# A change to a kernel

A Trainium2 kernel in raw Bass. Each change is traced through the code before it is run; then its result is given, and at the end why.

## The inputs

From the reference program:

~~~python
D_MODEL = 1024
BATCH = 1
SEQ = 256
DEPTH = 1
N_MIXERS = 4
HEAD_DIM = 64
N_Q_HEADS = D_MODEL // HEAD_DIM
N_KV_HEADS = 4
GQA_GROUP = N_Q_HEADS // N_KV_HEADS
ATTN_Q_DIM = N_Q_HEADS * HEAD_DIM
ATTN_KV_DIM = N_KV_HEADS * HEAD_DIM
ATTN_IN_DIM = ATTN_Q_DIM + 2 * ATTN_KV_DIM
SWA_WINDOW = 128
SWA_BLOCK = 128
MOBA_BLOCK = 256
MOBA_TOP_K = 3
MOBA_Q_CHUNK = 64
GLA_HEADS = 4
GLA_KEY_DIM = D_MODEL // (2 * GLA_HEADS)
GLA_VAL_DIM = D_MODEL // GLA_HEADS
GLA_GATE_RANK = 16
GLA_GATE_TEMP = 16.0
GLA_IN_DIM = 2 * GLA_HEADS * GLA_KEY_DIM + 2 * GLA_HEADS * GLA_VAL_DIM + GLA_GATE_RANK
HGRN_EXPAND = 128
HGRN_HEADS = D_MODEL // HGRN_EXPAND
HGRN_KEY_DIM = HGRN_EXPAND
HGRN_VAL_DIM = D_MODEL // HGRN_HEADS
HGRN_IN_DIM = 4 * D_MODEL
LIN_CHUNK = 64
D_FF = ((8 * D_MODEL + 3 * 256 - 1) // (3 * 256)) * 256
RMS_EPS = 1e-6
DEPTH_2 = 2
N_EVEN = (DEPTH_2 + 1) // 2
N_ODD = DEPTH_2 // 2
A_WIDTH = D_MODEL // 2
A_HEADS = 4
A_HEAD_DIM = A_WIDTH // A_HEADS
C_NOPE = 64
def setup_inputs(seed=0):
    out = dict(first_inputs(seed))
    for name, value in second_inputs(seed + 1).items():
        if name != "x":
            out[name + "_2"] = value
    return out
def setup_inputs(seed=0):
    import zlib
    import numpy as np
    out = dict(_drawn_inputs(seed))
    spreads = {}
    factors = {'norm_mix': 3.932,
     'norm_ffn': 3.049,
     'ab_norm_2': 3.131,
     'ab_head_g_2': 8.0,
     'ab_v_g_2': 6.694,
     'ab_bs_2': 6.406,
     'c_norm_2': 8.0,
     'c_q_g_2': 8.0,
     'c_kv_g_2': 8.0,
     'ffn_norm_2': 2.67,
     'final_norm_2': 2.84}
    for name, (base, spread) in spreads.items():
        noise = np.random.default_rng([zlib.crc32(name.encode()), seed]).standard_normal(out[name].shape)
        drawn = base * np.exp(spread * noise) if base else spread * noise
        out[name] = __import__('jax').numpy.asarray(drawn.astype(out[name].dtype))
    for name, factor in factors.items():
        out[name] = (out[name] * factor).astype(out[name].dtype)
    return out
~~~

## The kernel

This version passes the check below. Parts that the changes do not touch are left out, as marked.

~~~python
import math
from contextlib import ExitStack
import concourse.bass as bass
from concourse import mybir
F32 = mybir.dt.float32
F32R = mybir.dt.float32r
I32 = mybir.dt.int32
ALU = mybir.AluOpType
ACT = mybir.ActivationFunctionType
AX = mybir.AxisListType.X
P = 128
SEQ = 256
NT = SEQ // P
DM = 1024
KT = DM // P
# ... lines 16 to 28 left out
CH, CN, CR, CV = 16, 64, 32, 64
CD = CN + CR
# ... lines 31 to 35 left out
SLOTS = 4
# ... lines 37 to 39 left out
        self.index, self.slot, self.use, self.prev, self.shape = index, slot, use, prev, shape
# ... lines 41 to 45 left out
    sched = {}
# ... lines 47 to 95 left out
def build(nc, t_in, out):
    sched, n_chunks = weight_schedule()
    order = [c for phase in sched.values() for c in phase]
    ctx = ExitStack()
    with ctx:
# ... lines 101 to 109 left out
        x_norm = sb("x_norm", [P, NT, DM])
        xT_hi = sb("xT_hi", [P, NT, KT, P], F32R)
        xT_lo = sb("xT_lo", [P, NT, KT, P], F32R)
# ... lines 113 to 117 left out
        ident = sb("ident", [P, P])
# ... lines 119 to 188 left out
        g4 = x_norm[0:AH, 0, :].rearrange("p (k t) -> p k t", k=4)
        g_am = x_norm[0:AH, 1, :].rearrange("p (k t) -> p k t", k=4)
        g_nM = x_norm[0:AH, 0, 0:2 * SEQ].rearrange("p (d t) -> p d t", d=2)
        used[0] = 0
        c_lat = take(P, NT, CIN)
        c_q = take(P, NT, CH * CD)
        c_k = take(P, NT, CH * CD)
        c_v = take(P, NT, CH * CV)
# ... lines 197 to 206 left out
        c_mx = take(P, CH, NT)
        c_nm = take(P, CH, NT)
        c_sum = take(P, NT, CH)
        c_rden = take(P, NT, CH)
        bank = [ctx.enter_context(nc.psum_tensor(f"bank{i}", [P, 512], F32)) for i in range(8)]
        S = {n: ctx.enter_context(nc.semaphore(n)) for n in (
            "hi_done lo_done mm_done acc_done x0_loaded x1_loaded sinks_loaded small_loaded ws_loaded pos_loaded "
            "gain_loaded cgain_loaded consts_ready dist_step "
            "resid_ready ssq_ready rstd_step rstd_ready xn_ready t_psum xTh_ready xTl_ready "
# ... lines 216 to 218 left out
            "swa_q_ready swa_k_ready swa_v_ready swa_scores swa_biased swa_nmax swa_probs swa_pt_psum "
            "swa_pt_ready swa_o_psum swa_o_ready swa_oT_psum swa_oh_ready swa_ol_ready "
            "g_raw_ready g4_loaded g_abs_ready g_ln_ready g_rows_ready g_cols_psum g_cols_ready g_em_ready "
# ... lines 222 to 228 stand in the diff
        loaded = [ctx.enter_context(nc.semaphore(f"slot{s}_loaded")) for s in range(SLOTS)]
        block = ctx.enter_context(nc.Block())
        ffn_phases = ("ffn2a", "ffn2b")
        AB_OUT_ORDER = (2, 3, 0, 1)
        ab_slot = (4, 5, 6, 7, 0, 1, 2, 3)
        AB_BANK = (4, 5, 0, 1, 6, 7, 2, 3, 0, 6, 7, 6, 7)
# ... lines 235 to 241 stand in the diff
        SWA_PT_BANK = ((2, 2, 2), (2, 2, 2), (2, 2, 2), (2, 0, 1))
        HALF_D = (slice(0, DM // 2), slice(DM // 2, DM))
        def half_turn(n, t, j):
            return 2 * turn[n, t] - 1 + j
        def kv_parts(i, n, t):
            src = bank[C_UKV_BANK[i][n][t]][:].rearrange("p (h e) -> p h e", e=CN + CV)
# ... lines 248 to 252 left out
        def _(sp):
            sp.dma_start(x_res[:, 0], t_in["x"][0, 0:P]).then_inc(S["x0_loaded"], 16)
            def load(ch, src, it=0, stride=0):
                if ch.prev is not None:
# ... lines 257 to 268 left out
            for i, ch in enumerate(sched["swa_out"]):
# ... lines 270 to 307 left out
            for i, ch in enumerate(sched["c_in"]):
                load(ch, cols(w, min(i * CW, CIN - CW), CW))
            for i, ch in enumerate(sched["c_uq"]):
                load(ch, cols(t_in["c_w_uq_2"][0], i * 512, 512))
            for i, ch in enumerate(sched["c_ukv"]):
                load(ch, cols(t_in["c_w_ukv_2"][0], i * DM, DM))
            w = by_rows(t_in["c_w_out_2"][0])
            for i, ch in enumerate(sched["c_out"]):
# ... lines 316 to 318 left out
            for t in range(NT):
                for j in range(2):
                    sp.wait_ge(S["xn_ready"], half_turn(7, t, j))
                    sp.dma_start(o[:, t, HALF_D[j]], x_norm[:, t, HALF_D[j]]).then_inc(S["out_stored"], 16)
# ... lines 323 to 326 left out
        def _(pool):
# ... lines 328 to 337 left out
            step(pool.memset(ident[:], 0.0))
            pool.affine_select(out=ident[:], in_=ident[:], compare_op=ALU.not_equal, fill=1.0, base=0,
# ... lines 340 to 385 left out
            def group_rstd(sumsq, ready, count=1, at=slice(0, 8)):
                pool.wait_ge(S[sumsq], count)
                step(pool.tensor_scalar(ab_ms[:, at], ab_ss[:, at], 1.0 / P, EPS, ALU.mult, ALU.add))
                pool.tensor_tensor(ab_rs[:, at], ab_ms[:, at], minus_half[:, at], ALU.pow).then_inc(S[ready], 1)
# ... lines 390 to 401 left out
            for t in range(NT):
                pool.wait_ge(S["c_ssq"], 2 * t + 2)
                for j, n in ((0, QL), (1, KVL)):
                    step(pool.tensor_scalar(c_ms[:, t, j:j + 1], c_ss[:, t, j:j + 1], 1.0 / n, EPS, ALU.mult, ALU.add))
                pool.tensor_tensor(c_rs[:, t], c_ms[:, t], minus_half[:, 0:2], ALU.pow).then_inc(S["c_rstd"], 1)
# ... lines 407 to 409 left out
        def _(act):
# ... lines 411 to 416 left out
            def high(ch, it=0, stride=0):
                act.wait_ge(loaded[ch.slot], 16 * (ch.use + 1) + it * (16 if stride else 0))
                if ch.prev is not None:
                    act.wait_ge(S["mm_done"], ch.prev + 1 + it * stride)
                act.activation(view(w_hi, ch), view(w_raw, ch), ACT.Copy).then_inc(S["hi_done"], 1)
            def high_upto(index):
                while split[0] < min(index, n_chunks):
                    high(order[split[0]])
                    split[0] += 1
# ... lines 426 to 450 left out
            def transposed_high(n, t):
                for half in range(2):
                    act.wait_ge(S["t_psum"], 4 * n + 2 * t + half + 1)
                    act.activation(xT_hi[:, t, 4 * half:4 * half + 4, :].rearrange("p k c -> p (k c)"),
                                   bank[2 * t + half][:], ACT.Copy).then_inc(S["xTh_ready"], 1)
            def enter(use, n, early, then):
                sum_squares(n, 0)
                sum_squares(n, 1)
                transposed_high(use, 0)
                high_upto(early)
                transposed_high(use, 1)
                high_upto(then)
# ... lines 463 to 470 left out
            act.wait_ge(S["mm_done"], c[0].index + 1)
            act.activation(swa_v.rearrange("p a b -> p (a b)"), bank[5][:], ACT.Copy).then_inc(S["swa_v_ready"], 1)
            high_upto(c[1].index + 1 + SLOTS)
            def queries(i):
                ch = c[2 + i]
                act.wait_ge(S["mm_done"], ch.index + 1)
                act.activation(swa_qT[:, 2 * i:2 * i + 2, :].rearrange("p a b -> p (a b)"), bank[(6, 7, 4, 5)[i]][:],
                               ACT.Copy, scale=HD ** -0.5).then_inc(S["swa_q_ready"], 1)
# ... lines 479 to 486 left out
            def swa_transposed(g):
                for u in range(3):
                    act.wait_ge(S["swa_pt_psum"], 3 * g + u + 1)
                    act.activation(swa_pT[:, g % 2, 4 * u:4 * u + 4, :].rearrange("p a b -> p (a b)"),
                                   bank[SWA_PT_BANK[g][u]][:], ACT.Copy).then_inc(S["swa_pt_ready"], 1)
                    if u == 0 and g >= 1:
                        swa_operand(g - 1)
            def swa_operand(g):
                act.wait_ge(S["swa_oT_psum"], g + 1)
                act.activation(xT_hi[:, :, 2 * g:2 * g + 2, :], bank[3][:].rearrange("p (t k c) -> p t k c", t=NT, k=2),
                               ACT.Copy).then_inc(S["swa_oh_ready"], 1)
# ... lines 498 to 519 left out
            def silu_gate(ch, i, it=0):
                act.wait_ge(S["mm_done"], ch.index + 1 + 3 * it)
                act.activation(ff_act[:], bank[0][:].rearrange("p (a b) -> p a b", a=2),
                               ACT.Silu).then_inc(S["ff1_sg"], 1)
            def hidden_high(i, it=0, buf=0):
                act.wait_ge(S["ff1_h"], i + 1 + it)
                act.activation(ff_hi[buf][:], ff_h[:], ACT.Copy).then_inc(S["ff1_hi"], 1)
            def first_hidden_high(transposed, count, ready):
                act.wait_ge(S[transposed], count)
                act.activation(ff_hi[0][:], bank[2][:].rearrange("p (a b) -> p a b", a=2), ACT.Copy).then_inc(S[ready], 1)
# ... lines 530 to 561 left out
            high_upto(c[0].index + SLOTS)
            for i in range(2):
                ch = c[i]
                act.wait_ge(S["mm_done"], ch.index + 1)
                for t in range(NT):
                    last = act.activation(ab_v1[:, t, 2 * i:2 * i + 2, 0:AD],
                                          bank[AB_BANK[i]][:, t * 256:t * 256 + 256].rearrange("p (a b) -> p a b", a=2), ACT.Copy)
                last.then_inc(S["v1_ready"], 1)
                high_upto(ch.index + 1 + SLOTS)
            act.wait_ge(S["small_loaded"], 64)
            act.wait_ge(S["mm_done"], c[2].index + 1)
# ... lines 573 to 578 left out
            high_upto(c[2].index + 1 + SLOTS)
            def pairs(i):
                return bank[AB_BANK[i]][:].rearrange("p (a b) -> p a b", a=2)
            for i in range(4):
                ch = c[3 + i]
                act.wait_ge(S["mm_done"], ch.index + 1)
                act.activation(ab_pad[:, 2 * i:2 * i + 2, 2:2 + SEQ], pairs(3 + i), ACT.Copy).then_inc(S["qk_padded"], 1)
                for f in range(2):
                    j = 8 * (CONV // 2) + 2 * i + f
                    last = act.activation(ab_cv[:, 2 * i + f], pairs(3 + i)[:, f], ACT.Copy, scale=pcols[:, j:j + 1])
                last.then_inc(S["conv_begun"], 1)
                high_upto(ch.index + 1 + SLOTS)
# ... lines 591 to 594 left out
            for i in range(2):
                ch = c[7 + i]
                act.wait_ge(S["mm_done"], ch.index + 1)
                act.activation(ab_vb[:, :, i * CW:(i + 1) * CW], pairs(7 + i), ACT.Gelu_apprx_tanh).then_inc(S["vb_ready"], 1)
                high_upto(ch.index + 1 + SLOTS)
            def gating_u(i):
                ch = c[9 + i]
                act.wait_ge(S["mm_done"], ch.index + 1)
                act.activation(ab_u[:, 2 * i:2 * i + 2, :], pairs(9 + i), ACT.Gelu_apprx_tanh).then_inc(S["u_ready"], 1)
            def output_gate(i):
                ch = c[11 + i]
                act.wait_ge(S["mm_done"], ch.index + 1)
# ... lines 607 to 614 left out
            def numerators(h):
                for d in range(2):
                    act.wait_ge(S["num_psum"], 2 * h + d + 1)
                    act.activation(ab_num[:, d, h], bank[4 + d][:, 0:2 * (AD + 1)].rearrange("p (t v) -> p t v", t=NT),
                                   ACT.Copy).then_inc(S["num_ready"], 1)
            def full_high(j):
                act.wait_ge(S["ab_full"], j + 1)
                k = ab_slot[j]
                act.activation(xT_hi[:, :, k, :], ab_cv[:, j, :].rearrange("p (t c) -> p t c", t=NT),
                               ACT.Copy).then_inc(S["ab_hi"], 1)
# ... lines 625 to 634 left out
            high_upto(c[9].index + 1 + SLOTS)
            numerators(1)
            decay_weights(3)
            high_upto(c[10].index + 1 + SLOTS)
# ... lines 639 to 644 left out
            high_upto(c[11].index + 1 + SLOTS)
            full_high(4)
            full_high(5)
            high_upto(c[12].index + 1 + SLOTS)
# ... lines 649 to 651 left out
            high_upto(o[0].index + 1 + SLOTS)
            high_upto(o[1].index + 1 + SLOTS)
            def relu_square(f, ch, i, buf, it=0):
                act.wait_ge(S["mm_done"], ch.index + 1 + 4 * it)
# ... lines 656 to 660 left out
            def squared_relu(f, after):
                c = sched[ffn_phases[f]]
                act.wait_ge(S["mm_done"], c[0].index + 1)
                act.activation(ff_act[:], bank[0][:].rearrange("p (a b) -> p a b", a=2), ACT.Relu).then_inc(S["ff2_relu"], 1)
                first_hidden_high("ff2_t", f + 1, "ff2_hi")
                high_upto(c[4].index + 1)
                relu_square(f, c[1], 1, 1)
                high_upto(c[5].index + 1)
# ... lines 669 to 680 left out
                high_upto(c[-2].index + 1)
                relu_square(f, c[-5], N2 - 2, 0)
                high_upto(c[-1].index + 2)
                relu_square(f, c[-3], N2 - 1, 1)
                high_upto(c[-1].index + 1 + after)
            c = sched["ffn2a"]
            enter(3, 4, 0, c[3].index + 1)
# ... lines 688 to 698 stand in the diff
                for j, a, b in ((0, 0, QL), (1, QL, QL + KVL)):
# ... lines 700 to 744 stand in the diff
            c = sched["ffn2b"]
            enter(6, 6, 0, c[3].index + 1)
            squared_relu(1, 0)
# ... lines 748 to 750 left out
        def _(dve):
# ... lines 752 to 757 left out
            def low(ch, it=0, stride=0):
                dve.wait_ge(S["hi_done"], ch.index + 1 + it * stride)
                dve.tensor_tensor(view(w_lo, ch), view(w_raw, ch), view(w_hi, ch).bitcast(F32),
                                  ALU.subtract).then_inc(S["lo_done"], 1)
            def low_upto(index):
                while split[0] < min(index, n_chunks):
                    low(order[split[0]])
                    split[0] += 1
# ... lines 766 to 771 left out
            def transposed_low(n, t):
                for half in range(2):
                    dve.wait_ge(S["xTh_ready"], 4 * n + 2 * t + half + 1)
                    k = slice(4 * half, 4 * half + 4)
                    dve.tensor_tensor(xT_lo[:, t, k, :].rearrange("p k c -> p (k c)"), bank[2 * t + half][:],
                                      xT_hi[:, t, k, :].rearrange("p k c -> p (k c)").bitcast(F32),
                                      ALU.subtract).then_inc(S["xTl_ready"], 1)
            def add_residual(n, t):
                for j, d in enumerate(HALF_D):
                    if (t, j) == (1, 1):
                        dve.wait_ge(S["mm_done"], sched[phase_of_norm[n]][-1].index + 1)
# ... lines 783 to 786 left out
            def enter(use, n, early, then):
                add_residual(n, 0)
                normalise(n, 0, x_norm)
                add_residual(n, 1)
                transposed_low(use, 0)
                normalise(n, 1, x_norm)
                low_upto(early)
                transposed_low(use, 1)
                low_upto(then)
# ... lines 796 to 814 left out
            normalise(0, 0, x_norm)
            low_upto(1)
            normalise(0, 1, x_norm)
            transposed_low(0, 0)
            low_upto(2)
            transposed_low(0, 1)
            low_upto(SLOTS)
            dve.wait_ge(S["mm_done"], c[1].index + 1)
            k_ps = bank[4][:].rearrange("p (f t) -> p f t", f=2)
            k_dst = swa_kT.rearrange("p (f r) t -> p f r t", r=2)
            for half in range(2):
                for dst in range(2):
                    last = dve.tensor_copy(k_dst[64 * dst:64 * dst + 64, :, half, :], k_ps[64 * half:64 * half + 64, :, :])
            last.then_inc(S["swa_k_ready"], 1)
            low_upto(c[1].index + 1 + SLOTS)
# ... lines 830 to 835 left out
            def swa_bias(g):
                hs = slice(4 * g, 4 * g + 4)
# ... lines 838 to 851 left out
                for t, (a, b) in enumerate(SWA_PARTS):
# ... lines 853 to 855 left out
            def swa_output(g):
                hs = slice(4 * g, 4 * g + 4)
# ... lines 858 to 860 left out
                for t in range(NT):
                    r = swa_rden[:, t, hs].unsqueeze(2).broadcast_to([P, 4, HD])
                    dve.tensor_tensor(x_norm[:, t, 256 * g:256 * g + 256].rearrange("p (h d) -> p h d", d=HD),
                                      bank[3][:, 256 * t:256 * t + 256].rearrange("p (h d) -> p h d", d=HD), r,
                                      ALU.mult).then_inc(S["swa_o_ready"], 1)
            def swa_operand(g):
                dve.wait_ge(S["swa_oh_ready"], g + 1)
                k = slice(2 * g, 2 * g + 2)
                dve.tensor_tensor(xT_lo[:, :, k, :], bank[3][:].rearrange("p (t k c) -> p t k c", t=NT, k=2),
                                  xT_hi[:, :, k, :].bitcast(F32), ALU.subtract).then_inc(S["swa_ol_ready"], 1)
# ... lines 871 to 888 left out
            def hidden(ch, i, it=0, buf=0):
                dve.wait_ge(S["ff1_sg"], i + 1 + it)
                dve.wait_ge(S["mm_done"], ch.index + 1 + 3 * it)
# ... lines 892 to 894 left out
                dve.tensor_tensor(ff_lo[buf][:], ff_h[:], ff_hi[buf][:].bitcast(F32), ALU.subtract).then_inc(S["ff1_lo"], 1)
            def first_hidden_low(high, count, ready):
                dve.wait_ge(S[high], count)
                dve.tensor_tensor(ff_lo[0][:], bank[2][:].rearrange("p (a b) -> p a b", a=2),
                                  ff_hi[0][:].bitcast(F32), ALU.subtract).then_inc(S[ready], 1)
            enter(1, 1, 0, c[3].index + 1)
            dve.wait_ge(S["ff1_sg"], 1)
            dve.wait_ge(S["mm_done"], c[1].index + 1)
# ... lines 903 to 976 left out
            low_upto(c[7].index + 1 + SLOTS)
            low_upto(c[8].index + 1 + SLOTS)
# ... lines 979 to 991 left out
            def full_low(j):
                dve.wait_ge(S["ab_hi"], j + 1)
                k = ab_slot[j]
                dve.tensor_tensor(xT_lo[:, :, k, :], ab_cv[:, j, :].rearrange("p (t c) -> p t c", t=NT),
                                  xT_hi[:, :, k, :].bitcast(F32), ALU.subtract).then_inc(S["ab_lo"], 1)
# ... lines 997 to 1015 left out
            low_upto(c[9].index + 1 + SLOTS)
            def sumsq_of_outputs(p):
                hs = slice(2 * p, 2 * p + 2)
# ... lines 1019 to 1039 left out
            def normalised_outputs(p):
                hs = slice(2 * p, 2 * p + 2)
# ... lines 1042 to 1054 left out
            low_upto(c[10].index + 1 + SLOTS)
# ... lines 1056 to 1060 left out
            low_upto(c[11].index + 1 + SLOTS)
# ... lines 1062 to 1065 left out
            low_upto(c[12].index + 1 + SLOTS)
# ... lines 1067 to 1069 left out
            low_upto(o[0].index + 1 + SLOTS)
            low_upto(o[1].index + 1 + SLOTS)
            enter(3, 4, 0, sched["ffn2a"][3].index + 1)
            def hidden2(f, i, buf, it=0):
# ... lines 1074 to 1077 left out
                dve.tensor_tensor(ff_lo[buf][:], ff_h[:], ff_hi[buf][:].bitcast(F32), ALU.subtract).then_inc(S["ff2_lo"], 1)
            def squared_relu(f, after):
# ... lines 1080 to 1083 left out
                low_upto(c[4].index + 1)
                hidden2(f, 1, 1)
                low_upto(c[5].index + 1)
# ... lines 1087 to 1096 left out
                low_upto(c[-2].index + 1)
                hidden2(f, N2 - 2, 0)
                low_upto(c[-1].index + 2)
                hidden2(f, N2 - 1, 1)
                low_upto(c[-1].index + 1 + after)
# ... lines 1102 to 1109 stand in the diff
                dve.wait_ge(S["c_rstd"], t + 1)
                for j, a, b in ((0, 0, QL), (1, QL, QL + KVL)):
                    dve.scalar_tensor_tensor(out=x_norm[:, t, a:b], in0=c_lat[:, t, a:b], scalar=c_rs[:, t, j:j + 1],
                                             in1=c_gain[:, a:b], op0=ALU.mult, op1=ALU.mult).then_inc(S["c_cn_ready"], 1)
            def latents_low(t):
                for half, n in ((0, 4), (1, 1)):
                    dve.wait_ge(S["c_xh"], 2 * t + half + 1)
                    k = slice(4 * half, 4 * half + n)
                    dve.tensor_tensor(xT_lo[:, t, k, :].rearrange("p k c -> p (k c)"), bank[2 * t + half][:, 0:n * P],
                                      xT_hi[:, t, k, :].rearrange("p k c -> p (k c)").bitcast(F32),
                                      ALU.subtract).then_inc(S["c_xl"], 1)
            def rope_key(t):
                x1, x2 = c_lat[:, t, QL + KVL:QL + KVL + HALF], c_lat[:, t, QL + KVL + HALF:CIN]
                dve.tensor_tensor(c_krt[:, 0, t], x1, cos[:, t], ALU.mult)
                dve.tensor_tensor(c_krt[:, 1, t], x2, sin[:, t], ALU.mult)
                dve.tensor_tensor(c_krt[:, 2, t], x1, sin[:, t], ALU.mult)
                step(dve.tensor_tensor(c_krt[:, 3, t], x2, cos[:, t], ALU.mult))
                dve.tensor_tensor(c_kr[:, t, 0:HALF], c_krt[:, 0, t], c_krt[:, 1, t], ALU.subtract)
# ... lines 1128 to 1148 stand in the diff
                cs = cos[:, t:t + 1, :].broadcast_to([P, CH, HALF])
                sn = sin[:, t:t + 1, :].broadcast_to([P, CH, HALF])
                tmp = [c_tmp[:, i].rearrange("p (h e) -> p h e", e=HALF) for i in range(4)]
                dve.tensor_tensor(tmp[0], x1, cs, ALU.mult)
                dve.tensor_tensor(tmp[1], x2, sn, ALU.mult)
                dve.tensor_tensor(tmp[2], x1, sn, ALU.mult)
                step(dve.tensor_tensor(tmp[3], x2, cs, ALU.mult))
                dve.tensor_tensor(x1, tmp[0], tmp[1], ALU.subtract)
                ins = dve.tensor_tensor(x2, tmp[2], tmp[3], ALU.add)
                if t == 0:
# ... lines 1159 to 1175 stand in the diff
            def mla_max(h):
# ... lines 1177 to 1182 stand in the diff
                step(dve.reciprocal(c_rden[:, :, hs], c_sum[:, :, hs]))
                for t in range(NT):
                    r = c_rden[:, t, hs].unsqueeze(2).broadcast_to([P, 8, CV])
                    dve.tensor_tensor(x_norm[:, t, 512 * half:512 * half + 512].rearrange("p (h d) -> p h d", d=CV),
                                      bank[6 + t][:].rearrange("p (h d) -> p h d", d=CV), r, ALU.mult).then_inc(S["c_o_ready"], 1)
            for h in range(CH + 1):
                if h < CH:
# ... lines 1190 to 1200 stand in the diff
            enter(6, 6, 0, sched["ffn2b"][3].index + 1)
            squared_relu(1, 0)
            for t in range(NT):
                add_residual(7, t)
                normalise(7, t, x_norm)
        @block.tensor
        def _(pe):
            def product(out, sh, sl, mh, ml, first, last):
                pe.matmul(out, sh, mh, start=first, stop=False)
# ... lines 1210 to 1213 left out
            def feature_major(ch, dst, between=None):
                hi, lo = view(w_hi, ch), view(w_lo, ch)
                n = ch.shape[1]
                for f in range(max(1, n // P)):
# ... lines 1218 to 1221 left out
                    for k in range(KT):
                        last = product(o, hi[:, k, f * w:(f + 1) * w], lo[:, k, f * w:(f + 1) * w],
                                       xT_hi[:, :, k, :], xT_lo[:, :, k, :], k == 0, k == KT - 1)
                last.then_inc(S["mm_done"], 1)
            def token_major(ch, dst, kts=KT, k0=0, ts=(0, 1), tile0=None):
                hi, lo = view(w_hi, ch), view(w_lo, ch)
                for t in ts:
                    for k in range(kts):
                        last = product(dst[t], xT_hi[:, t, k0 + k, :], xT_lo[:, t, k0 + k, :], hi[:, k, :], lo[:, k, :],
# ... lines 1231 to 1233 left out
                    if t == NT - 1:
                        last.then_inc(S["mm_done"], 1)
            def accumulate(ch, stat_hi, stat_lo, first=False, end=False, ts=(0, 1), phase_end=False):
                hi, lo = view(w_hi, ch), view(w_lo, ch)
                for t in ts:
                    for j in range(2):
                        for k in range(2):
                            last = product(bank[4 + 2 * t + j][:], stat_hi(t, k), stat_lo(t, k),
                                           hi[:, k, 512 * j:512 * j + 512], lo[:, k, 512 * j:512 * j + 512],
                                           first and k == 0, end and k == 1)
                        if phase_end and (t, j) != (1, 1):
                            last.then_inc(S["acc_done"], 1)
                    if t == NT - 1:
                        last.then_inc(S["mm_done"], 1)
            def operand_out(ch, i, **more):
                arrived(ch)
                accumulate(ch, lambda t, k: xT_hi[:, t, 2 * i + k, :], lambda t, k: xT_lo[:, t, 2 * i + k, :], **more)
            def transpose_tile(t, n=None):
                for half in range(2):
                    if n is not None:
                        pe.wait_ge(S["xn_ready"], half_turn(n, t, half))
                    for k in range(4):
                        kk = 4 * half + k
# ... lines 1257 to 1263 stand in the diff
                    visits[0](0)
                transpose_tile(1, n)
                for visit in visits[1:]:
# ... lines 1267 to 1272 stand in the diff
                feature_major(ch, dst, **more)
            def hidden_transposes(ready, count, done):
                def blocks():
                    pe.wait_ge(S[ready], count)
                    for k in range(2):
                        for t in range(NT):
                            at = (NT * k + t) * P
                            last = pe.transpose(bank[2][:, at:at + P], ff_h[:, t, k * P:(k + 1) * P], ident[:])
# ... lines 1281 to 1284 left out
            def by_tile(ch, dst, **more):
                def visit(t):
                    if t == 0:
                        arrived(ch)
                    token_major(ch, dst, ts=(t,), **more)
                return visit
            pe.wait_ge(S["consts_ready"], 1)
            c = sched["swa_in"]
            enter(0, 0, [by_tile(c[0], halves(5))])
# ... lines 1294 to 1304 left out
            pe.transpose(bank[0][:, 0:48], prows, ident[0:48, 0:48]).then_inc(S["params_psum"], 1)
            pe.wait_ge(S["ws_loaded"], 32)
            for g in range(BG):
                last = pe.transpose(bank[1][:, g * P:(g + 1) * P], ws[:, g, :], ident[:])
# ... lines 1309 to 1312 left out
            def swa_scores(h):
# ... lines 1314 to 1316 left out
                at = slice(64 * (h % 2), 64 * (h % 2) + 64)
# ... lines 1318 to 1322 left out
            def swa_transposes(g, u):
# ... lines 1324 to 1328 left out
                for b in range(4):
                    j, part = (4 * u + b) // 3, (4 * u + b) % 3
                    last = pe.transpose(bank[SWA_PT_BANK[g][u]][:, b * P:(b + 1) * P],
                                        swa_s[:, g % 2, j, 1 + part * P:1 + (part + 1) * P], ident[:])
# ... lines 1333 to 1353 left out
            def swa_operand(g):
                pe.wait_ge(S["swa_o_ready"], 2 * (g + 1))
                for t in range(NT):
                    for k in range(2):
                        at = (2 * t + k) * P
                        kk = 2 * g + k
                        last = pe.transpose(bank[3][:, at:at + P], x_norm[:, t, kk * P:(kk + 1) * P], ident[:])
# ... lines 1361 to 1372 left out
            operand_out(o[0], 0, first=True)
            scores_and_transposes(2)
            swa_values(2)
            operand_out(o[1], 1)
            scores_and_transposes(3)
            swa_values(3)
            operand_out(o[2], 2, ts=(0,))
            swa_operand(3)
            pe.wait_ge(S["swa_ol_ready"], 4)
            operand_out(o[3], 3, ts=(0,), end=True, phase_end=True)
            operand_out(o[2], 2, ts=(1,))
            operand_out(o[3], 3, ts=(1,), end=True, phase_end=True)
# ... lines 1385 to 1394 left out
            enter(1, 1, [by_tile(c[0], halves(0)), by_tile(c[1], halves(1))])
            gate(c[2], 1, between=hidden_transposes("ff1_h", 1, "ff1_t"))
            down(c[3], 0, first=True)
# ... lines 1398 to 1419 left out
            enter(2, 3, [by_tile(c[i], halves(AB_BANK[i])) for i in range(2)])
            for i in range(2, 9):
# ... lines 1422 to 1424 left out
                if i == 8:
                    pe.wait_ge(S["g_rows_ready"], 1)
                    pe.wait_ge(S["qk_padded"], 1)
                    for t in range(NT):
                        for k in range(4):
                            at = 16 * t + 4 * k
                            last = pe.transpose(bank[1][:, at:at + 4], g_am[:, k, t * P:(t + 1) * P], ident[0:AH, 0:AH])
# ... lines 1432 to 1451 left out
            def summed(h):
                pe.wait_ge(S["w_ready"], h + 1)
                for d in range(2):
# ... lines 1455 to 1461 left out
                    for t, srcs in blocks:
                        for m, (s, at) in enumerate(srcs):
# ... lines 1464 to 1492 left out
            def outputs_T(p):
                pe.wait_ge(S["hn_ready"], p + 1)
                for h in (2 * p, 2 * p + 1):
                    for t in range(NT):
                        at = (h % 2) * SEQ + t * P
                        last = pe.transpose(bank[2 + p][:, at:at + P], ab_sq[:, 2 * h + t, :], ident[:])
# ... lines 1499 to 1506 left out
            operand_out(o[0], AB_OUT_ORDER[0], first=True)
            operand_out(o[1], AB_OUT_ORDER[1], ts=(0,))
            outputs_T(1)
            operand_out(o[1], AB_OUT_ORDER[1], ts=(1,))
            pe.wait_ge(S["ab_lo"], 8)
            for t in range(NT):
                operand_out(o[2], AB_OUT_ORDER[2], ts=(t,))
                operand_out(o[3], AB_OUT_ORDER[3], ts=(t,), end=True, phase_end=True)
# ... lines 1515 to 1522 left out
            def squared_relu(f, use, n):
                c = sched[ffn_phases[f]]
                enter(use, n, [by_tile(c[0], halves(0))])
                whole(c[1], bank[1], between=hidden_transposes("ff2_h", N2 * f + 1, "ff2_t"))
                down2(f, c[2], 0, 0, first=True)
# ... lines 1528 to 1535 left out
                for t in range(NT):
                    down2(f, c[-2], N2 - 2, 0, ts=(t,))
                    down2(f, c[-1], N2 - 1, 1, ts=(t,), end=True, phase_end=True)
            squared_relu(0, 3, 4)
            c = sched["c_in"]
            visits = []
            for i, ch in enumerate(c):
# ... lines 1543 to 1549 stand in the diff
                    for k in range(n):
# ... lines 1551 to 1556 stand in the diff
                token_major(ch, [bank[b][:] for b in C_UQ_BANK[i]], QL // P, ts=(t,), tile0="c_uq0_done")
            def keys_values(i, t):
                ch = sched["c_ukv"][i]
                arrived(ch)
                hi, lo = view(w_hi, ch), view(w_lo, ch)
                for n in range(2):
                    for k in range(2):
                        last = product(bank[C_UKV_BANK[i][n][t]][:], xT_hi[:, t, 3 + k, :], xT_lo[:, t, 3 + k, :],
# ... lines 1565 to 1590 stand in the diff
                for i, src in enumerate((c_q, c_k)):
                    for t in range(NT):
                        at = (2 * i + t) * P
                        last = pe.transpose(b[0:CD, at:at + P], src[:, t, h * CD:(h + 1) * CD], ident[:])
                last.then_inc(S["c_qkT_psum"], 1)
            def mla_scores(h):
# ... lines 1597 to 1600 left out
                qk = c_qkT[0:CD, h % 2]
                for t in range(NT):
                    last = pe.matmul(b[:, t * SEQ:(t + 1) * SEQ], qk[:, t, :], qk[:, 2:4, :].rearrange("p a b -> p (a b)"),
                                     start=True, stop=True)
# ... lines 1605 to 1610 stand in the diff
                        at = (2 * t + k) * P
                        last = pe.transpose(b[:, at:at + P], c_p[:, h % 2, t, k * P:(k + 1) * P], ident[:])
                last.then_inc(S["c_pt_psum"], 1)
            def mla_values(h):
                pe.wait_ge(S["c_pt_ready"], h + 1)
                if h == 8:
                    pe.wait_ge(S["c_o_ready"], 2)
                o = slice((h % 8) * CV, (h % 8) * CV + CV)
                for t in range(NT):
                    for k in range(2):
# ... lines 1621 to 1642 stand in the diff
            squared_relu(1, 6, 6)
INPUTS = ("x", "norm_mix", "norm_ffn", "swa_w_in", "swa_sinks", "swa_w_out", "ffn_w_gate_up", "ffn_w_down",
          "final_norm", "positions_2", "ab_norm_2", "ab_w_in_2", "ab_conv_2", "ab_gate_b_2", "ab_head_g_2",
          "ab_v_g_2", "ab_ws_2", "ab_bs_2", "ab_w_out_2", "c_norm_2", "c_w_in_2", "c_q_g_2", "c_kv_g_2",
# ... lines 1647 to 1661 left out
~~~

## The check

Each version is built for the chip and then run in the instruction-level simulator with its race detector on. The run must end, and the outputs must be finite and agree with the reference within bounds. A version can fail by a data race, a semaphore race, a deadlock, NaN or inf, wrong values, a read of memory that it has not written, or a refusal by the build. The simulator fills memory that was never written with NaN and refuses most reads of bytes that still belong to an earlier tile.

## Change 1, to the kernel above

~~~diff
--- before.py
+++ after.py
@@ -222,7 +222,7 @@
             "qk_padded conv_begun conv_ready qk_ready v1_ready u_ready vb_ready sig_ready "
             "vb_sumsq vb_rstd vn_ready sp_psum sp_read nM_psum e_exp e_ready st_psum w_ready num_psum num_ready "
             "h_sumsq h_rstd hn_ready hT_psum ab_full ab_hi ab_lo pads_ready "
-            "c_in0_done c_uq0_done c_lat_ready c_ssq c_rstd c_cn_ready c_t_psum c_xh c_xl c_q_ready c_q1_ready c_kv_ready c_rope_ready "
+            "c_in0_done c_uq0_done c_lat_ready c_ssq c_rstd c_cn_ready c_t_psum c_xh c_xl c_q_ready c_q1_ready c_kv0_ready c_kv1_ready c_rope_ready "
             "c_qkT_psum c_qkT_ready c_scores c_nmax c_probs c_pt_psum c_pt_ready c_o_psum c_o_ready "
             "out_stored"
         ).split()}
@@ -235,7 +235,7 @@
         phase_of_norm = {1: "swa_out", 2: "ffn1", 4: "ab_out", 5: "ffn2a", 6: "c_out", 7: "ffn2b"}
         additions = {n: i for i, n in enumerate(phase_of_norm)}
         C_UQ_BANK = ((4, 5), (6, 7), (0, 1))
-        C_UKV_BANK = (((4, 2), (6, 3)), ((5, 0), (7, 1)))
+        C_UKV_BANK = (((4, 2), (6, 3)), ((5, 4), (7, 6)))
         norm_order = ([(n, t) for n in (0, 1) for t in range(NT)] + [(2, 0), (3, 0), (2, 1), (3, 1)]
                       + [(n, t) for n in (4, 5, 6, 7) for t in range(NT)])
         turn = {nt: i + 1 for i, nt in enumerate(norm_order)}
@@ -688,11 +688,11 @@
             squared_relu(0, 2)
             c = sched["c_in"]
             enter(4, 5, c[2].index + 1, c[0].index + SLOTS)
-            for t in range(NT):
+            def latents_in(t):
                 if t == 0:
                     act.wait_ge(S["c_in0_done"], 1)
                 else:
-                    act.wait_ge(S["mm_done"], c[2].index + 1)
+                    act.wait_ge(S["mm_done"], sched["c_in"][2].index + 1)
                 act.activation(c_lat[:, t, 0:512], bank[4 + 2 * t][:], ACT.Copy).then_inc(S["c_lat_ready"], 1)
                 act.activation(c_lat[:, t, 512:CIN], bank[5 + 2 * t][:, 3 * CW - CIN:CW], ACT.Copy).then_inc(S["c_lat_ready"], 1)
                 act.wait_ge(S["c_lat_ready"], 2 * t + 2)
@@ -700,45 +700,58 @@
                     if j or t:
                         act.wait_ge(S["c_ssq"], 2 * t + j)
                     act.activation(x_norm[:, t, a:b], c_lat[:, t, a:b], ACT.Square, accum_out=c_ss[:, t, j:j + 1]).then_inc(S["c_ssq"], 1)
-            high_upto(c[0].index + 1 + SLOTS)
-            high_upto(c[1].index + 1 + SLOTS)
-            q = sched["c_uq"]
-            for t in range(NT):
+            def latents_high(t):
                 for half, n in ((0, 4), (1, 1)):
                     act.wait_ge(S["c_t_psum"], 2 * t + half + 1)
                     act.activation(xT_hi[:, t, 4 * half:4 * half + n, :].rearrange("p k c -> p (k c)"),
                                    bank[2 * t + half][:, 0:n * P], ACT.Copy).then_inc(S["c_xh"], 1)
-                if t == 0:
-                    high_upto(c[2].index + 1 + SLOTS)
-                    for i in range(3):
-                        act.wait_ge(S["c_uq0_done"], i + 1)
-                        act.activation(c_q[:, 0, i * 512:(i + 1) * 512], bank[C_UQ_BANK[i][0]][:],
-                                       ACT.Copy).then_inc(S["c_q_ready"], 1)
-            for i in range(3):
-                high_upto(q[i].index + 1 + SLOTS)
-            c = sched["c_ukv"]
-            for i, ch in enumerate(c):
-                act.wait_ge(S["mm_done"], ch.index + 1)
+            def queries(i):
+                act.wait_ge(S["c_uq0_done"], i + 1)
+                act.activation(c_q[:, 0, i * 512:(i + 1) * 512], bank[C_UQ_BANK[i][0]][:],
+                               ACT.Copy).then_inc(S["c_q_ready"], 1)
+            def keys_values(i):
+                act.wait_ge(S["mm_done"], sched["c_ukv"][i].index + 1)
                 for n in range(2):
                     for src, dst in kv_parts(i, n, 0):
                         last = act.activation(dst, src, ACT.Copy)
-                last.then_inc(S["c_kv_ready"], 1)
-                high_upto(ch.index + 1 + SLOTS)
+                last.then_inc(S["c_kv0_ready"], 1)
+            q = sched["c_uq"]
+            latents_in(0)
+            high_upto(c[0].index + 1 + SLOTS)
+            high_upto(c[1].index + 1 + SLOTS)
+            latents_high(0)
+            latents_in(1)
+            queries(0)
+            queries(1)
+            high_upto(c[2].index + 1 + SLOTS)
+            queries(2)
+            latents_high(1)
+            high_upto(q[0].index + 1 + SLOTS)
+            keys_values(0)
+            keys_values(1)
             def mla_probabilities(h):
                 act.wait_ge(S["c_nmax"], h + 1)
                 for t in range(NT):
                     act.activation(c_p[:, h % 2, t], bank[2 + h % 2][:, t * SEQ:(t + 1) * SEQ], ACT.Exp, scale=CD ** -0.5,
                                    bias=c_nm[:, h, t:t + 1], accum_out=c_sum[:, t, h:h + 1]).then_inc(S["c_probs"], 1)
+            def output_high(half):
+                for t in range(NT):
+                    act.wait_ge(S["t_psum"], 4 * 5 + 2 * half + t + 1)
+                    act.activation(xT_hi[:, t, 4 * half:4 * half + 4, :].rearrange("p k c -> p (k c)"),
+                                   bank[2 * half + t][:], ACT.Copy).then_inc(S["xTh_ready"], 1)
             def mla_transposed_p(h):
                 act.wait_ge(S["c_pt_psum"], h + 1)
                 act.activation(c_pT[:, h % 2].rearrange("p a b -> p (a b)"), bank[4 + h % 2][:], ACT.Copy).then_inc(S["c_pt_ready"], 1)
             for h in range(CH + 1):
                 if h < CH:
                     mla_probabilities(h)
+                if h == CH:
+                    output_high(0)
                 if h >= 1:
                     mla_transposed_p(h - 1)
-            transposed_high(5, 0)
-            transposed_high(5, 1)
+                if h in (2, 4, 6, 8):
+                    high_upto(sched["c_out"][h // 2 - 1].index + 1)
+            output_high(1)
             c = sched["c_out"]
             for ch in c[:2]:
                 high_upto(ch.index + 1 + SLOTS)
@@ -1102,8 +1115,6 @@
             squared_relu(0, 2)
             c = sched["c_in"]
             enter(4, 5, c[2].index + 1, c[0].index + SLOTS)
-            low_upto(c[0].index + 1 + SLOTS)
-            low_upto(c[1].index + 1 + SLOTS)
             dve.wait_ge(S["rope_ready"], 1)
             dve.wait_ge(S["cgain_loaded"], 32)
             def latents(t):
@@ -1128,21 +1139,6 @@
                 step(dve.tensor_tensor(c_kr[:, t, HALF:CR], c_krt[:, 2, t], c_krt[:, 3, t], ALU.add))
                 kr_all = c_k[:, t].rearrange("p (h e) -> p h e", e=CD)[:, :, CN:CD]
                 step(dve.tensor_copy(kr_all, c_kr[:, t:t + 1, :].broadcast_to([P, CH, CR])))
-            latents(0)
-            latents_low(0)
-            latents(1)
-            low_upto(c[2].index + 1 + SLOTS)
-            latents_low(1)
-            rope_key(0)
-            rope_key(1)
-            c = sched["c_uq"]
-            for i, ch in enumerate(c):
-                dve.wait_ge(S["mm_done"], ch.index + 1)
-                t = 1
-                dve.tensor_copy(c_q[:, t, i * 512:(i + 1) * 512], bank[C_UQ_BANK[i][t]][:]).then_inc(S["c_q1_ready"], 1)
-                low_upto(ch.index + 1 + SLOTS)
-            dve.wait_ge(S["c_q_ready"], 3)
-            dve.wait_ge(S["c_q1_ready"], 3)
             def rope_q(t):
                 q = c_q[:, t].rearrange("p (h e) -> p h e", e=CD)
                 x1, x2 = q[:, :, CN:CN + HALF], q[:, :, CN + HALF:CD]
@@ -1159,17 +1155,35 @@
                     step(ins)
                 else:
                     ins.then_inc(S["c_rope_ready"], 1)
-            def values(i, ch):
-                dve.wait_ge(S["mm_done"], ch.index + 1)
+            def queries(i):
+                dve.wait_ge(S["mm_done"], sched["c_uq"][i].index + 1)
+                dve.tensor_copy(c_q[:, 1, i * 512:(i + 1) * 512], bank[C_UQ_BANK[i][1]][:]).then_inc(S["c_q1_ready"], 1)
+            def keys_values(i):
+                dve.wait_ge(S["mm_done"], sched["c_ukv"][i].index + 1)
                 for n in range(2):
                     for src, dst in kv_parts(i, n, 1):
                         last = dve.tensor_copy(dst, src)
-                last.then_inc(S["c_kv_ready"], 1)
-                low_upto(ch.index + 1 + SLOTS)
+                last.then_inc(S["c_kv1_ready"], 1)
+            q = sched["c_uq"]
+            latents(0)
+            low_upto(c[0].index + 1 + SLOTS)
+            latents_low(0)
+            low_upto(c[1].index + 1 + SLOTS)
+            latents(1)
+            rope_key(0)
+            low_upto(c[2].index + 1 + SLOTS)
+            latents_low(1)
+            rope_key(1)
+            dve.wait_ge(S["c_q_ready"], 3)
             rope_q(0)
-            values(0, sched["c_ukv"][0])
+            queries(0)
+            low_upto(q[0].index + 1 + SLOTS)
+            queries(1)
+            queries(2)
+            dve.wait_ge(S["c_q1_ready"], 3)
             rope_q(1)
-            values(1, sched["c_ukv"][1])
+            keys_values(0)
+            keys_values(1)
             def mla_qk(h):
                 dve.wait_ge(S["c_qkT_psum"], h + 1)
                 dve.tensor_copy(c_qkT[0:CD, h % 2].rearrange("p a b -> p (a b)"), bank[h % 2][0:CD, :]).then_inc(S["c_qkT_ready"], 1)
@@ -1177,6 +1191,13 @@
                 dve.wait_ge(S["c_scores"], h + 1)
                 step(dve.tensor_reduce(c_mx[:, h], bank[2 + h % 2][:].rearrange("p (t k) -> p t k", t=NT), axis=AX, op=ALU.max))
                 dve.tensor_scalar(c_nm[:, h], c_mx[:, h], -(CD ** -0.5), None, ALU.mult).then_inc(S["c_nmax"], 1)
+            def output_low(half):
+                for t in range(NT):
+                    dve.wait_ge(S["xTh_ready"], 4 * 5 + 2 * half + t + 1)
+                    k = slice(4 * half, 4 * half + 4)
+                    dve.tensor_tensor(xT_lo[:, t, k, :].rearrange("p k c -> p (k c)"), bank[2 * half + t][:],
+                                      xT_hi[:, t, k, :].rearrange("p k c -> p (k c)").bitcast(F32),
+                                      ALU.subtract).then_inc(S["xTl_ready"], 1)
             def mla_output(half):
                 dve.wait_ge(S["c_o_psum"], 8 * half + 8)
                 hs = slice(8 * half, 8 * half + 8)
@@ -1190,11 +1211,13 @@
                     mla_qk(h)
                 if h >= 1:
                     mla_max(h - 1)
+                if h in (4, 6, 8, 10):
+                    low_upto(sched["c_out"][h // 2 - 2].index + 1)
                 if h == 10:
                     mla_output(0)
+            output_low(0)
             mla_output(1)
-            transposed_low(5, 0)
-            transposed_low(5, 1)
+            output_low(1)
             c = sched["c_out"]
             low_upto(c[0].index + 1 + SLOTS)
             low_upto(c[1].index + 1 + SLOTS)
@@ -1257,7 +1280,7 @@
                         last = pe.transpose(bank[2 * t + half][:, k * P:(k + 1) * P],
                                             x_norm[:, t, kk * P:(kk + 1) * P], ident[:])
                     last.then_inc(S["t_psum"], 1)
-            def enter(use, n, visits=()):
+            def enter(use, n, visits=(), before_last=None):
                 transpose_tile(0, n)
                 if visits:
                     pe.wait_ge(S["xTl_ready"], 4 * use + 2)
@@ -1267,6 +1290,8 @@
                     visit(0)
                 pe.wait_ge(S["xTl_ready"], 4 * use + 4)
                 for visit in visits:
+                    if before_last and visit is visits[-1]:
+                        before_last()
                     visit(1)
             def whole(ch, dst, **more):
                 arrived(ch)
@@ -1543,7 +1568,6 @@
                 n = ch.shape[1]
                 dst = [bank[4 + 2 * t + i // 2][:, (i % 2) * CW:(i % 2) * CW + n] for t in range(NT)]
                 visits.append(by_tile(ch, dst, tile0="c_in0_done" if i == 2 else None))
-            enter(4, 5, visits)
             def latents(t):
                 pe.wait_ge(S["c_cn_ready"], 2 * t + 2)
                 for half, n in ((0, 4), (1, 1)):
@@ -1551,6 +1575,7 @@
                         kk = 4 * half + k
                         last = pe.transpose(bank[2 * t + half][:, k * P:(k + 1) * P], x_norm[:, t, kk * P:(kk + 1) * P], ident[:])
                     last.then_inc(S["c_t_psum"], 1)
+            enter(4, 5, visits, before_last=lambda: latents(0))
             def queries(i, t):
                 ch = sched["c_uq"][i]
                 arrived(ch)
@@ -1565,26 +1590,29 @@
                                        hi[:, k, 512 * n:512 * n + 512], lo[:, k, 512 * n:512 * n + 512], k == 0, k == 1)
                 if t == NT - 1:
                     last.then_inc(S["mm_done"], 1)
-            latents(0)
             pe.wait_ge(S["c_xl"], 2)
+            queries(0, 0)
             pe.wait_ge(S["c_lat_ready"], 4)
-            queries(0, 0)
             queries(1, 0)
+            queries(2, 0)
             latents(1)
-            queries(2, 0)
             pe.wait_ge(S["c_q_ready"], 2)
+            keys_values(0, 0)
             pe.wait_ge(S["c_xl"], 4)
-            keys_values(0, 0)
             for i in range(3):
                 queries(i, 1)
             keys_values(0, 1)
-            for ready in ("c_q_ready", "c_q1_ready"):
-                pe.wait_ge(S[ready], 3)
+            pe.wait_ge(S["c_q1_ready"], 2)
             keys_values(1, 0)
+            pe.wait_ge(S["c_kv0_ready"], 1)
             keys_values(1, 1)
-            pe.wait_ge(S["c_kv_ready"], 4)
-            pe.wait_ge(S["c_rope_ready"], 1)
             def mla_qk(h):
+                if h == 0:
+                    pe.wait_ge(S["c_q_ready"], 3)
+                    pe.wait_ge(S["c_rope_ready"], 1)
+                if h in (0, CH // 2):
+                    pe.wait_ge(S["c_kv0_ready"], 2 * h // CH + 1)
+                    pe.wait_ge(S["c_kv1_ready"], 2 * h // CH + 1)
                 if h >= 2:
                     pe.wait_ge(S["c_qkT_ready"], h - 1)
                 b = bank[h % 2]
@@ -1605,6 +1633,9 @@
                 last.then_inc(S["c_scores"], 1)
             def mla_pT(h):
                 pe.wait_ge(S["c_probs"], 2 * (h + 1))
+                if h == 0:
+                    pe.wait_ge(S["c_kv0_ready"], 2)
+                    pe.wait_ge(S["c_kv1_ready"], 2)
                 b = bank[4 + h % 2]
                 for t in range(NT):
                     for k in range(2):
@@ -1621,22 +1652,33 @@
                         last = pe.matmul(bank[6 + t][:, o], c_pT[:, h % 2, 2 * t + k, :], c_v[:, k, h * CV:(h + 1) * CV],
                                          start=k == 0, stop=k == 1)
                 last.then_inc(S["c_o_psum"], 1)
+            def output_T(half):
+                pe.wait_ge(S["c_o_ready"], 2 * (half + 1))
+                for t in range(NT):
+                    for k in range(4):
+                        kk = 4 * half + k
+                        last = pe.transpose(bank[2 * half + t][:, k * P:(k + 1) * P],
+                                            x_norm[:, t, kk * P:(kk + 1) * P], ident[:])
+                    last.then_inc(S["t_psum"], 1)
             for r in range(CH + 3):
                 if r < CH:
                     mla_qk(r)
                 if 0 <= r - 1 < CH:
                     mla_scores(r - 1)
+                if r == CH:
+                    output_T(0)
                 if 0 <= r - 2 < CH:
                     mla_pT(r - 2)
                 if 0 <= r - 3 < CH:
                     mla_values(r - 3)
-            pe.wait_ge(S["c_o_ready"], 4)
-            for t in range(NT):
-                transpose_tile(t)
+            o = sched["c_out"]
+            pe.wait_ge(S["xTl_ready"], 4 * 5 + 2)
+            operand_out(o[0], 0, first=True, ts=(0,))
+            output_T(1)
+            operand_out(o[1], 1, ts=(0,))
+            operand_out(o[0], 0, first=True, ts=(1,))
+            operand_out(o[1], 1, ts=(1,))
             pe.wait_ge(S["xTl_ready"], 4 * 5 + 4)
-            o = sched["c_out"]
-            operand_out(o[0], 0, first=True)
-            operand_out(o[1], 1)
             for t in range(NT):
                 operand_out(o[2], 2, ts=(t,))
                 operand_out(o[3], 3, ts=(t,), end=True, phase_end=True)
~~~

### Trace

1. Hunks in order.
 - Semaphore names: `c_kv_ready` becomes `c_kv0_ready` and `c_kv1_ready`.
 - `C_UKV_BANK`: chunk 1, tile 1 moves from banks 0, 1 to 4, 6.
 - ACT: `latents_in`, `latents_high`, `queries`, `keys_values` become functions in a new order. `output_high(half)` replaces `transposed_high(5, t)`. `high_upto` for c_out moves into the head loop.
 - DVE: the same regrouping. `output_low(half)` is new, and lows for c_out move into the head loop.
 - PE: `enter` gains `before_last`, and `latents(0)` runs before the last tile-1 visit. Queries, keys and values are reordered, `output_T(half)` is new, and the first c_out products go tile by tile.

2. Names. `c_kv0_ready` is incremented only on ACT and `c_kv1_ready` only on DVE, so each count has one source. PE waits use only these names. On ACT and DVE `c` is still `sched["c_in"]` at every `high_upto(c[2].index + 1 + SLOTS)`, since the old reassignments went with their blocks. The inner function `latents` is defined before the moved `enter(4, 5, ...)`.

3. Does `latents(0)` inside `enter` deadlock? Number the chunks c_in 0–2, c_uq 3–5, c_ukv 6–7, c_out 8–11, taking the chunk before in a slot as four earlier (the schedule itself is left out). PE runs every visit(0), then visits 0 and 1 for tile 1, then waits `c_cn_ready` >= 2. That needs DVE `latents(0)`, `c_rstd`, Pool, `c_ssq` 2 and ACT `latents_in(0)`, which needs only `c_in0_done`, raised by visits[2](0). Nothing there needs visits[2](1). ACT then does high(4) and high(5), which need the tile-1 visits of chunks 0 and 1; both precede the pause. Closed.

4. Buffers at that pause. `latents(0)` writes banks 0 and 1; their use-4 contents were read before `xTl_ready` >= 4*use+4. `latents_high(0)` overwrites `xT_hi[:, 0]`, whose readers on PE are the visit(0) products, earlier on PE than the transposes that raise `c_t_psum`; the Trainium skill says matmuls complete in program order. The remaining visit reads `xT_hi[:, 1]`. `x_norm[:, 1]` becomes Square scratch only in `latents_in(1)`, after `mm_done` of chunk 2, past the tile-1 transposes.

5. Bank 4: is `queries(0, 0)` early, now that `c_lat_ready` >= 4 follows it? It needs only ACT's tile-0 reads. ACT itself waits `c_lat_ready` >= 2 before its squares, and the chain through `c_ssq`, `c_rstd`, `c_cn_ready` and PE covers that. `queries(1, 0)` writes bank 6, after `c_lat_ready` 4. `queries(2, 0)` writes bank 0, after `c_xl` >= 2.

6. Other bank reuse.
 - `latents(1)`: banks 2, 3, idle since use 4.
 - `keys_values(0, 0)`: banks 4, 6, after `c_q_ready` >= 2, ACT's reads of exactly these.
 - `queries(i, 1)`: banks 5, 7, 1. The first two were emptied by `c_lat_ready` 4, bank 1 by `c_xl` 2.
 - `keys_values(0, 1)`: banks 2, 3, after `c_xl` >= 4.
 - `keys_values(1, 0)`: banks 5, 7, after `c_q1_ready` >= 2.
 - `keys_values(1, 1)`: banks 4, 6, after `c_kv0_ready` >= 1, ACT's copy of chunk 0 tile 0.

7. Progress through this part. ACT after `queries(1)`: high(6) needs `mm_done` of chunk 2, then `queries(2)`, `latents_high(1)`, then high(7) needing `queries(0, 1)`. PE reaches that through `keys_values(0, 0)`, which needs low(6). DVE does low(6) before `latents_low(1)`. DVE blocks on `c_q_ready` 3; that needs `queries(2, 0)` and low(5), done just after `latents_low(0)`. DVE then takes `queries(0)`, low(7), `queries(1)`, `queries(2)`. PE's wait for `c_q1_ready` 2 precedes its use of chunk 7, and low(7) lies between the two increments without needing PE beyond `queries(0, 1)`. No cycle.

8. Entry to the heads. `mla_qk(0)` uses bank 0, covered by `c_q_ready` 3. `mla_qk(1)` uses bank 1, covered by `c_rope_ready`, which follows DVE's `c_q1_ready` 3 wait. The `c_k` rope columns are from `rope_key`, earlier on DVE with steps. Head 0 waits for one count of each kv semaphore and head 8 for 2*8//16+1 = 2: eight heads per 1024-column chunk. Banks 2 and 3 for scores were emptied at `c_kv1_ready` 1. `mla_pT(0)` waits for both counts at 2, emptying banks 4–7. `rope_q(0)` before the tile-1 copies touches `c_q[:, 0]` only, and its closing step protects `c_tmp`.

9. c_out weights in the loop. ACT at h=2,4,6,8 prepares chunks 8–11, whose predecessors 4–7 are finished by PE before head 0. DVE lows follow at h=4,6,8,10. At h=10 DVE needs ACT's h=8, which needs prob(8) and pT(7); `c_nmax` 9 was raised by DVE at h=9 and PE's pT(7) is at r=9. No loop of waits. `mla_output(0)` after it waits for `c_o_psum` 8 from r=10, and PE stops for it only at r=11.

10. `output_T(0)` at r=16. PE runs `mla_scores(15)`, then transposes columns 0:512 into banks 0, 1. `c_o_ready` 2 was already needed by `mla_values(8)`. The banks' last reader is the `c_qkT` copy of heads 14 and 15; the wait in `mla_scores` is in left-out lines 1597-1600, but that function reads `c_qkT`, which this copy writes. Counts: `t_psum` 21 and 22 for half 0, matching `4 * 5 + 2 * half + t + 1`; half 1 gives 23, 24. ACT's h=16 runs `output_high(0)` after prob(15) and trans(14). PE's pT(14) follows the transposes, so trans(14) and then `output_high(0)` can proceed; PE's `mla_values(15)` wants trans(15), just after. DVE needs `xTh_ready` 21, 22, then goes on to `mla_output(1)`. No cycle.

11. Does early `output_high(0)` clobber `xT_hi`? The readers of latent k-tiles 0–4 on PE are queries and keys, all before the heads. The same order covers `xT_lo`, written after `xTh_ready`.

12. c_out products. `operand_out(o[0], 0, first=True, ts=(0,))` writes banks 4, 5; their last readers are the `c_pT` copies, covered by `c_pt_ready` 16 in `mla_values(15)`. It reads k-tiles 0, 1 and o[1] reads 2, 3, all half 0, ready at `xTl_ready` 22 for both tiles. `output_T(1)` waits `c_o_ready` 4, so banks 6, 7 are read out before the ts=(1,) products start there. Its banks 2, 3 were last read by prob(14) and prob(15), covered by `c_probs` 32 in `mla_pT(15)`. DVE does not depend on PE's first products while producing `mla_output(1)`. Each bank starts with o[0] at k=0 once and ends with o[3]; o[0]'s and o[1]'s `mm_done` come at t=1, in chunk order. o[2], o[3] wait for `xTl_ready` 24.

13. Tail. High(12), high(13) wait for o[0], o[1], raised without them. `acc_done` still gets three increments from o[3]. Use 6 waits from 4*6 on, and PE's banks 0–3 were drained by `xTl_ready` 24.

14. Weighing: no unordered access, no miscounted wait and no cycle was found. The riskiest new access is `keys_values(1, 1)` writing banks 4, 6, closed by `pe.wait_ge(S["c_kv0_ready"], 1)`; next is `output_T(0)` in banks 0, 1, which rests partly on left-out lines. The forecast is a pass.

Verdict before the run: it passes the check (chance of passing: 88 in 100).

### Result

The version passed the check.

## Why change 1 passed

A near version deadlocked:

~~~text
DeadlockException: Deadlock detected!
simulate(): machine quiescent with 30 timeline(s) still parked — deadlock:
  core 0 I-1119: parked on SemWait { wait: SyncWait { sync_type: semaphore, id: 208, ant_name: Some("c_nmax"), wait_mode: sem_ge_imm, wait_value: Some(3), wait_reg: None }, receive_overhead_ns: 8 }
  core 0 I-2065: parked on SemWait { wait: SyncWait { sync_type: semaphore, id: 100, ant_name: Some("hi_done"), wait_mode: sem_ge_imm, wait_value: Some(101), wait_reg: None }, receive_overhead_ns: 7 }
[cut]
~~~

From that version to this one:

~~~diff
--- before.py
+++ after.py
@@ -1212,6 +1212,6 @@
                 if h >= 1:
                     mla_max(h - 1)
-                if h in (2, 4, 6, 8):
-                    low_upto(sched["c_out"][h // 2 - 1].index + 1)
+                if h in (4, 6, 8, 10):
+                    low_upto(sched["c_out"][h // 2 - 2].index + 1)
                 if h == 10:
                     mla_output(0)
~~~

The easiest place to break is the c_out weight split inside the head loop. ACT and DVE each feed the other there. ACT runs `high_upto` at h = 2, 4, 6, 8, after `mla_probabilities(h)`, which waits for `c_nmax` at h + 1. DVE raises that count in `mla_max(h)`, on its next trip, h + 1. So a DVE wait for the high part must come after that `mla_max(h)`.

`if h in (4, 6, 8, 10)` with `h // 2 - 2` does this. DVE at h = 4 asks for `c_out[0]`, which ACT splits at its h = 2. That needs `c_nmax` 3, raised by DVE at h = 3. Each later pair has the same two trips of lag, up to DVE h = 10 against ACT h = 8.

The near version had `(2, 4, 6, 8)` with `h // 2 - 1`. DVE at h = 2 had raised `c_nmax` only to 2 and then waited for the high part. ACT at h = 2 waited for `c_nmax` 3 before reaching `high_upto`. The message shows both waits: `c_nmax` 3 on I-1119 (ACT by the code) and `hi_done` 101 on I-2065 (likely DVE's `low` of `c_out[0]`, since the index is not printed). The deciding rule comes from the code: each engine waits in program order, so neither wait could end.

On a chip. No chip run of this version is shown, and a pass in the simulator leaves that open.

The trace in hindsight. The forecast was right. Step 9 decided it: it paired ACT's h = 2, 4, 6, 8 with DVE's h = 4, 6, 8, 10 and found `c_nmax` 9 raised by DVE at h = 9. It worked only the last pair. Recounted, the first closes alike, with `c_nmax` 3 raised at h = 3. Step 3 rested on a slot rule (the chunk four earlier) whose schedule is left out, and steps 7, 9 and 13 use it. Step 10 leaned on the left-out wait in `mla_scores`. The pass settles both doubts for the simulator only.

To carry over. When weight splitting moves into a loop that two engines run in step, compare the trip on which each engine waits with the trip on which the other raises that count, on the first pair as well as the last. A consumer whose wait precedes its own increment for the producer's current trip deadlocks if the producer waits for that increment before reaching what the consumer waits for.
